# A change to a kernel

A Trainium2 kernel in raw Bass. Each change is traced through the code before it is run; then its result is given, and at the end why.

## The inputs

From the reference program:

~~~python
D_MODEL = 1024
BATCH = 1
SEQ = 512
DEPTH = 2
CTX_LEN = 256
GRID_W = 64
MIX_W = D_MODEL
FOURIER_W = MIX_W // 4
FOURIER_GROUPS = 4
FOURIER_GD = FOURIER_W // FOURIER_GROUPS
POOL_W = MIX_W // 4
POOL_WINDOWS = (2, 4, 8, 16)
POOL_GD = POOL_W // len(POOL_WINDOWS)
ATTN_W = MIX_W - FOURIER_W - POOL_W
QK_DIM = 64
V_DIM = 2 * QK_DIM
N_HEADS = ATTN_W // V_DIM
QK_W = N_HEADS * 2 * QK_DIM
Q_BLOCK = 128
ROPE_THETA = 10000.0
EPS = 1e-6
A_OFF = 0
B_OFF = A_OFF + FOURIER_W
Q_OFF = B_OFF + POOL_W
K_OFF = Q_OFF + QK_W
V_OFF = K_OFF + QK_W
G_OFF = V_OFF + ATTN_W
IN_W = G_OFF + MIX_W
HEAD_DIM = 128
RET_HEADS = D_MODEL // (2 * HEAD_DIM)
RET_DK = HEAD_DIM
RET_DV = HEAD_DIM
HGRN_HEADS = D_MODEL // (2 * HEAD_DIM)
HGRN_DK = HEAD_DIM
HGRN_DV = HEAD_DIM
RET_WIDTH = RET_HEADS * RET_DV
HGRN_WIDTH = HGRN_HEADS * HGRN_DV
MIX_WIDTH = RET_WIDTH + HGRN_WIDTH
RET_QK_W = RET_HEADS * RET_DK
HGRN_QK_W = HGRN_HEADS * HGRN_DK
IN_COLS = sum(SPLIT_SIZES)
D_FF = 2816
def setup_inputs(seed=0):
    out = dict(first_inputs(seed))
    for name, value in second_inputs(seed + 1).items():
        if name != "x":
            out[name + "_2"] = value
    return out
def setup_inputs(seed=0):
    import zlib
    import numpy as np
    out = dict(_drawn_inputs(seed))
    spreads = {}
    factors = {'norm_g': 3.99,
     'qk_norm_g': 8.0,
     'lam_vecs': 4.487,
     'subln_g': 7.383,
     'ret_norm_w_2': 26.189,
     'hgrn_norm_w_2': 27.146,
     'hgrn_lb_logits_2': 8.0,
     'norm1_w_2': 6.784,
     'norm2_w_2': 7.677,
     'ada_b_2': 3.791,
     'conv_b_2': 47.022,
     'final_norm_w_2': 7.33}
    for name, (base, spread) in spreads.items():
        noise = np.random.default_rng([zlib.crc32(name.encode()), seed]).standard_normal(out[name].shape)
        drawn = base * np.exp(spread * noise) if base else spread * noise
        out[name] = jnp.asarray(drawn.astype(out[name].dtype))
    for name, factor in factors.items():
        out[name] = (out[name] * factor).astype(out[name].dtype)
    return out
~~~

## The kernel

This version passes the check below. Parts that the changes do not touch are left out, as marked.

~~~python
import math
from collections import namedtuple
import numpy as np
import concourse.bass as bass
from concourse import mybir
F32 = mybir.dt.float32
F32R = mybir.dt.float32r
BF16 = mybir.dt.bfloat16
I32 = mybir.dt.int32
ALU = mybir.AluOpType
ACT = mybir.ActivationFunctionType
AX = mybir.AxisListType.X
P = 128
D = 1024
KT = D // P
TX = 512
TC = 256
TA = TX + TC
EPS = 1e-6
GRID_W = 64
QK = 64
HEADS = 4
FF = 2816
FFH = FF // P // 2
# ... lines 25 to 30 left out
X_, C_ = slice(0, TX), slice(TX, TA)
HALVES = (slice(0, QK), slice(QK, P))
LENGTHS = (((0, TX), (TX, TC)), ((0, TX),))
# ... lines 34 to 37 left out
SH1, SC1, G1, SH2, SC2, G2 = range(0, 48, 8)
# ... lines 39 to 42 left out
    at, places = 0, {}
# ... lines 44 to 75 left out
    half = np.kron(np.eye(2), np.ones((QK, QK)))
# ... lines 77 to 90 left out
    rows = TX // GRID_W
# ... lines 92 to 124 left out
    for half in LEVELS:
# ... lines 126 to 130 left out
SIGNALS = """
# ... lines 132 to 150 left out
    bound_max bound_exp bounds_ready layer_vectors_ready
    r_rotated r_v_turned r_v_copied r_scored r_decayed r_combined r_stored
# ... lines 153 to 158 stand in the diff
Tile = namedtuple("Tile", "stage n k ring source pair parts evac")
Chunk = namedtuple("Chunk", "place buffer landed free done source conditions outs")
# ... lines 161 to 165 left out
class Kernel:
    def __init__(self, nc, dram):
        self.nc, self.dram = nc, dram
        self.sem = Signals(*(nc.alloc_semaphore(name) for name in SIGNALS))
# ... lines 170 to 183 left out
    def place(self, name, shape, dt=F32, at=None):
        size = 4
        for n in shape[1:]:
            size *= n
        t = self.nc.alloc_sbuf_tensor_at(name, shape, dt, offset=self.top if at is None else at)
        if at is None:
            self.top += (size + 31) // 32 * 32
        return t
    def place_shared(self):
        self.top = 16640
        self.xT = self.place("xT", [P, KT, TA])
# ... lines 195 to 202 left out
        self.small = self.place("small", [P, 64])
        self.roots = self.place("inverse_roots", [P, 48])
        self.ssq = self.place("summed_squares", [P, TA])
        self.lower = self.top
        self.ps = self.nc.alloc_psum_tensor("ps", [P, 8, 512], F32)
# ... lines 208 to 247 left out
        self.conditions = self.place("conditions", [P, 2, D])
# ... lines 249 to 259 left out
    def place_second(self):
# ... lines 261 to 268 left out
        self.h2 = [self.place(f"h_second_{n}", [P, KT, TX], F32R) for n in ("hi", "lo")]
# ... lines 270 to 277 left out
        gates = self.top
# ... lines 279 to 290 left out
        self.conv = self.place("conv", [P, TX], at=base + 2 * FFH * 2048)
        self.actf = self.place("act_value", [P, TX], at=base + 2 * FFH * 2048 + 2048)
# ... lines 293 to 298 stand in the diff
        self.gains2, self.keep = self.small[:, 32:48], self.small[:, 48:52]
        self.bounds = self.small[:, 52:60].rearrange("p (l h) -> p l h", l=2)
# ... lines 301 to 303 left out
    def modulation(self, l, first, n=1):
# ... lines 305 to 309 left out
    def weight_tile(self, name, l, n, first=0, k=KT):
        return self.dram[name][l].rearrange("(k p) n -> p k n", p=P)[:, first:first + k, n * P:(n + 1) * P]
    def plan_tiles(self):
        self.tiles, self.stage_tiles, s = [], {}, self.sem
        only_x = lambda j: [(j, 0, TX)]
        rows = lambda pair: [[x[:, q, :] for q in range(x.shape[1])] for x in pair]
        h, h2, mixed2, act = rows((self.h_hi, self.h_lo)), rows(self.h2), rows(self.mixed), rows((self.act_hi, self.act_lo))
        mixed = [[self.proj_r[:, at[n], :] for n in range(KT)] for at in (GATE_AT, VALUE_AT)]
        def add(stage, n, k, ring, source, pair, parts, evac):
            self.stage_tiles.setdefault(stage, []).append(len(self.tiles))
            self.tiles.append(Tile(stage, n, k, ring, source, pair, parts, evac))
        heads = [tile + r for r in range(HEADS) for tile in (TILE_K, TILE_Q, TILE_V)]
        for l in (0, 1):
            bank = 1
            for n in (*range(TILE_Q), *heads, *range(TILE_G, TILE_G + KT)):
                parts = []
# ... lines 326 to 329 left out
            for n in range(8):
                parts = [((1 if l else 2) * (n % 2) + p, *cut) for p, cut in enumerate(LENGTHS[l])]
                add(("out", l), n, KT, 0, self.weight_tile("w_out", l, n), mixed, parts, "v")
# ... lines 333 to 345 stand in the diff
        counts, halves, occupant = {"a": 0, "v": 0}, 0, {}
        self.part_done, self.part_read, self.bank_free, self.evacuated = [], [], [], []
# ... lines 348 to 362 left out
        self.buffers, self.landed, self.load_after, self.round_after, self.split_after = [], [], [], [], []
        self.split, splits, at = [], [0, 0], {}
# ... lines 365 to 371 stand in the diff
        loads, inside, free = [[0, 0, 0], [0, 0, 0]], {}, []
        for u, t in enumerate(self.tiles):
# ... lines 374 to 398 left out
        first, skips = {"in2": (0, (10, 20)), "out2": (1, ()), "ffn": (0, (20, 21))}[stage[0]]
# ... lines 400 to 403 left out
    def plan_chunks(self):
        self.chunks, self.chunks_done = {}, {}
        done, turns, landed, last = 0, {}, [0, 0], {}
        def beside(stage, i, place, source, conditions, outs):
            nonlocal done
            turn = turns[place] = turns.get(place, -1) + 1
# ... lines 410 to 427 left out
        early = [(0, 16 + c) for c in range(8)] + [(1, c) for c in range(16)]
# ... lines 429 to 456 left out
def round_tile(k, u):
    raw, hi, _ = k.buffers[u]
    k.nc.scalar.wait_ge(*k.landed[u])
    if k.round_after[u]:
        k.nc.scalar.wait_ge(*k.round_after[u])
    k.nc.scalar.activation(hi, raw, ACT.Copy).then_inc(k.sem.weight_rounded, 1)
def split_tile(k, u):
    if k.split[u][0] is not k.sem.weight_split:
        return
    raw, hi, lo = k.buffers[u]
    k.nc.gpsimd.wait_ge(k.sem.weight_rounded, u + 1)
    if k.split_after[u]:
        k.nc.gpsimd.wait_ge(*k.split_after[u])
    k.nc.gpsimd.tensor_tensor(lo, raw, hi.bitcast(F32), ALU.subtract).then_inc(k.sem.weight_split, 1)
def split_tile_vector(k, u):
    if k.split[u][0] is not k.sem.weight_split_v:
        return
    raw, hi, lo = k.buffers[u]
    k.nc.vector.wait_ge(k.sem.weight_rounded, u + 1)
# ... lines 476 to 482 stand in the diff
    if rows[0] == 0:
        tensor.wait_ge(*k.split[u])
        if k.bank_free[u][p]:
            tensor.wait_ge(*k.bank_free[u][p])
    for q in rows:
        if ready:
            ready(q)
        cut = slice(q * P, (q + 1) * P)
        for n, (w, x) in enumerate(((hi, t.pair[0]), (hi, t.pair[1]), (lo, t.pair[0]))):
            last = tensor.matmul(k.ps[:, bank, 0:count], w[:, cut], x[q][:, first:first + count],
# ... lines 493 to 498 stand in the diff
    t, tensor = k.tiles[u], k.nc.tensor
    _, hi, lo = k.buffers[u]
    bank, first, count = t.parts[p]
# ... lines 502 to 519 left out
def multiply_tile(k, u, ready=None, after=None):
    for p in range(len(k.tiles[u].parts)):
        multiply_part(k, u, p, ready, after)
def multiply_staggered(k, u, lags, ready):
    for step in range(KT + lags[-1]):
        for n, lag in enumerate(lags):
            if 0 <= step - lag < KT:
                for p in range(len(k.tiles[u + n].parts)):
                    multiply_rows(k, u + n, p, (step - lag,), ready)
# ... lines 529 to 534 stand in the diff
        if first and i == 0:
            split_tile(k, own[first])
        elif i >= first and (u != own[-1] or then):
            split_tile(k, u + 1)
# ... lines 539 to 558 stand in the diff
            evacuate(u)
# ... lines 560 to 572 stand in the diff
def load_chunks(k, stage, i):
    for c in k.chunks.get((stage, i), ()):
        if c.free:
            k.nc.gpsimd.wait_ge(k.sem.mod_done, c.free)
        k.nc.gpsimd.dma_start(k.mod_places[c.place][1][c.buffer][:, :], c.source).then_inc(c.landed[0], 16)
# ... lines 578 to 580 left out
def sum_chunk(k, c):
    vector, (conditions, w, products) = k.nc.vector, k.mod_places[c.place]
    vector.wait_ge(k.sem.condition_ready, c.conditions)
    vector.wait_ge(*c.landed)
    for n, (v, out, bias) in enumerate(c.outs):
        if c.done + n:
            vector.wait_ge(k.sem.mod_done, c.done + n)
        vector.tensor_tensor_reduce(out=products[:, :], in0=w[c.buffer][:, :], in1=conditions[:, v, :], scale=1.0,
                                    scalar=bias, op0=ALU.mult, op1=ALU.add, accum_out=out).then_inc(k.sem.mod_done, 1)
# ... lines 590 to 592 left out
def scalar_load_condition(k, place, v, which, done=0):
# ... lines 594 to 597 left out
def silu_conditions(k, place, earlier, rows):
    k.nc.scalar.wait_ge(k.sem.condition_landed, 16 * (earlier + len(rows)))
# ... lines 600 to 602 left out
def add_squares(k, x, cut, square, n, apart=True):
    vector = k.nc.vector
    squared = vector.tensor_tensor(square, x, x, ALU.mult)
    if n == KT - 1 and apart:
        squared.then_inc(k.sem.last_squared, 1)
# ... lines 608 to 610 left out
    if n == (KT - 2 if apart else KT - 1):
        added.then_inc(k.sem.squares_summed, 1)
    else:
        settle_vector(k, added)
# ... lines 615 to 620 stand in the diff
def norm_tensor(k, call, t):
    s, tensor = k.sem, k.nc.tensor
    sums = [part[:, q:q + 1] for part in norm_sums(k, call) for q in range(part.shape[1])]
    def add(q, squares, start, stop):
        return tensor.matmul(sums[q], squares[:, q * P:(q + 1) * P], k.ones[:, 0:1], start=start, stop=stop)
    tensor.wait_ge(s.squares_summed, call + 1)
    if call == 0:
        for q in range(6):
            last = add(q, k.ssq, True, True)
    else:
# ... lines 631 to 637 stand in the diff
            add(q, k.ssq, True, False)
            last = add(q, square, False, True)
    last.then_inc(s.norm_summed, 1)
    tensor.wait_ge(s.norm_inverted, call + 1)
    for q in range(t // P):
        over = k.roots[:, q:q + 1].broadcast_to([P, P])
        last = tensor.matmul(spread_roots(k, t)[:, q * P:(q + 1) * P], over, k.ident, start=True, stop=True)
    last.then_inc(s.norm_spread, 1)
def norm_ready(k, call):
    def ready(q):
        n = 3 * call + q // 3 + 1
        if q % 3:
            k.nc.tensor.wait_ge(k.sem.h_low_g, 5 * call + q - q // 3)
        else:
            k.nc.tensor.wait_ge(k.sem.h_low_v, n)
    return ready
def norm_invert(k, call, t):
    vector, roots = k.nc.vector, k.roots[:, 0:t // P]
    vector.wait_ge(k.sem.norm_rooted, call + 1)
    vector.reciprocal(roots, roots).then_inc(k.sem.norm_inverted, 1)
def norm_root(k, call, t):
    scalar = k.nc.scalar
    scalar.activation(k.small[:, 60:61], k.eps[:, 0:1], ACT.Sqrt)
    scalar.wait_ge(k.sem.norm_summed, call + 1)
    at = 0
    for part in norm_sums(k, call):
        n = part.shape[1]
        last = scalar.activation(k.roots[:, at:at + n], part, ACT.Sqrt, bias=k.eps[:, 0:1], scale=1.0 / D)
        at += n
    last.then_inc(k.sem.norm_rooted, 1)
def norm_vector(k, call, t, segments, tmp, h, pair, gains=None):
# ... lines 669 to 673 left out
    def scale(q):
# ... lines 675 to 687 left out
        for first, count, gain, shift in segments:
# ... lines 689 to 700 left out
    for turn in range(KT + 2):
# ... lines 702 to 707 left out
def norm_scalar(k, call, t, segments, tmp, pair, gains=None, third=None):
    s, scalar = k.sem, k.nc.scalar
    norm_root(k, call, t)
    for q in range(KT):
        if gains and q % 4 == 0:
            gains(q // 4)
        if third is not None and q == 2:
            round_tile(k, third)
        scalar.wait_ge(s.normed, 8 * call + q + 1)
        for first, count, gain, shift in segments:
            cut = slice(first, first + count)
            last = scalar.activation(pair[0][:, q, cut], tmp[q % 3][:, cut], ACT.Identity, bias=shift[:, q:q + 1],
                                     scale=gain[:, q:q + 1])
            if first + count < t:
                settle_scalar(k, last)
        last.then_inc(s.h_high, 1)
def norm_gpsimd(k, call, t, h, pair, middle=None, third=None):
    s, gpsimd = k.sem, k.nc.gpsimd
    for q in range(KT):
        if middle and q in (0, 3):
            middle(q // 3)
        if third is not None and q == 3:
            split_tile(k, third)
        if q % 3:
            gpsimd.wait_ge(s.modulated, 8 * call + q + 1)
            gpsimd.wait_ge(s.h_high, 8 * call + q + 1)
            gpsimd.tensor_tensor(pair[1][:, q, 0:t], h[q % 3][:, 0:t], pair[0][:, q, 0:t].bitcast(F32),
                                 ALU.subtract).then_inc(s.h_low_g, 1)
def settle_scalar(k, instruction):
    instruction.then_inc(k.sem.scalar_step, 1)
    k.scalar_steps += 1
    k.nc.scalar.wait_ge(k.sem.scalar_step, k.scalar_steps)
STEPS = 4 * 24
FIRST_LAGS, SECOND_LAGS = (0, 4), (0, 2, 3)
# ... lines 742 to 763 left out
def place_of(k, i, cut=slice(0, TA)):
    return k.proj[:, i, cut]
def key_place(k, h, cut=slice(0, TA)):
    return k.proj[:, 4 + 3 * h, cut]
def query_place(k, h, cut=slice(0, TA)):
# ... lines 769 to 848 left out
    n, tensor, (first, length, g) = k.sem, k.nc.tensor, pool_parts(l)[m]
# ... lines 850 to 854 left out
    n, tensor, at, own = k.sem, k.nc.tensor, HEADS * l + h, k.stage_tiles["in", l]
# ... lines 856 to 897 left out
    n, tensor, at = k.sem, k.nc.tensor, unit(l, h, j)
    first, count = keys_of(j)
    cut = slice(j * P, (j + 1) * P)
# ... lines 901 to 915 left out
        last = tensor.matmul(out, k.a_qz[:, at % 2, m, :], k.proj_r[:, 4 + 3 * h, keys], start=False, stop=True)
# ... lines 917 to 922 left out
        at, (first, count) = unit(l, h, j), keys_of(j)
# ... lines 924 to 932 left out
        at, (first, count) = unit(l, h, j), keys_of(j)
# ... lines 934 to 948 left out
    for heads, _, summed, _, spread in HEAD_GROUPS:
        if summed <= s < summed + len(heads):
            sum_first_head(k, l, heads[s - summed])
        at = s - spread
# ... lines 953 to 964 left out
        at = 6 * (h % 2) + c
        last = tensor.matmul(k.ps[:, 7, at:at + 1], k.head_sq[h % 2][:, c * P:(c + 1) * P], k.ones[:, 0:1], start=True,
                             stop=True)
    last.then_inc(n.head_summed, 1)
def spread_first_head(k, l, h, p, bank):
    n, tensor, (first, count) = k.sem, k.nc.tensor, LENGTHS[l][p]
# ... lines 971 to 974 left out
        at = 6 * (h % 2) + first // P + c
        last = tensor.matmul(k.ps[:, bank, c * P:(c + 1) * P], k.head_roots[:, at:at + 1].broadcast_to([P, P]), k.ident,
                             start=True, stop=True)
    last.then_inc(n.head_spread, 1)
def first_scalar(k, l):
    own = k.stage_tiles["in", l]
# ... lines 981 to 1014 left out
    bank, first, count = t.parts[p]
    product, cut = k.ps[:, bank, 0:count], slice(first, first + count)
# ... lines 1017 to 1028 left out
        at = HEADS * l + h
# ... lines 1030 to 1054 left out
        product = k.ps[:, (2, 5, 6, 3)[s - 11], :]
# ... lines 1056 to 1077 left out
    n, scalar, (first, length, g) = k.sem, k.nc.scalar, pool_parts(l)[m]
# ... lines 1079 to 1082 left out
    n, scalar, at = k.sem, k.nc.scalar, HEADS * l + h
# ... lines 1084 to 1100 left out
    n, scalar, at = k.sem, k.nc.scalar, HEADS * l + h
# ... lines 1102 to 1116 left out
    n, scalar, at = k.sem, k.nc.scalar, unit(l, h, j)
# ... lines 1118 to 1131 left out
        last = vector.tensor_scalar(k.a_qz[other, :, m, :], k.squares[other, 0:2, :], 0.0, None, ALU.mult)
# ... lines 1133 to 1138 left out
        at = unit(l, h, j)
# ... lines 1140 to 1143 left out
        at, (first, count) = unit(l, h, j), keys_of(j)
# ... lines 1145 to 1150 left out
        at, (first, count) = unit(l, h, j), keys_of(j)
# ... lines 1152 to 1162 left out
    for g, (heads, squared, _, rooted, _) in enumerate(HEAD_GROUPS):
# ... lines 1164 to 1181 left out
    roots = roots_of_group(k, g)
# ... lines 1183 to 1190 left out
    own = k.stage_tiles["in", l]
# ... lines 1192 to 1222 left out
    bank, first, count = k.tiles[u].parts[p]
    vector.wait_ge(n.gate_curved, KT * parts_of(0) * l + parts_of(l) * (i - 16) + p + 1)
    place = place_of(k, GATE_AT[i - 16], slice(first, first + count))
# ... lines 1226 to 1230 left out
    first, length, g = pool_parts(l)[m]
    cut, edge = slice(first, first + length), 16
# ... lines 1233 to 1244 left out
    for dst, src, d0, d1, reach, rows in sums:
# ... lines 1246 to 1248 left out
    for rows, src in ((low, 1), (high, 2)):
# ... lines 1250 to 1255 left out
        last = vector.tensor_tensor(mean[rows, g, cut], mean[rows, g, cut], pad[rows, 0, edge:edge + length], ALU.subtract)
# ... lines 1257 to 1260 left out
    n, vector, at = k.sem, k.nc.vector, HEADS * l + h
# ... lines 1262 to 1274 left out
        place, sines = (key_place, query_place)[j](k, h, X_), k.ssq[:, X_]
# ... lines 1276 to 1283 left out
        first, count = LENGTHS[0][j]
        place = key_place(k, h, slice(first, first + count))
# ... lines 1286 to 1289 left out
    n, vector, at, t = k.sem, k.nc.vector, HEADS * l + h, SPAN[l]
# ... lines 1291 to 1301 left out
        for cut in (slice(0, 2 * P), slice(2 * P, t)):
# ... lines 1303 to 1308 left out
    n, vector, at = k.sem, k.nc.vector, unit(l, h, j)
# ... lines 1310 to 1316 left out
    n, vector, at = k.sem, k.nc.vector, unit(l, h, j)
# ... lines 1318 to 1328 left out
    for g, (heads, _, summed, rooted, spread) in enumerate(HEAD_GROUPS):
# ... lines 1330 to 1333 left out
        at = s - spread
# ... lines 1335 to 1340 left out
        totals, at = k.first_sums[:, h, 0:blocks], 6 * (h % 2)
        settle_vector(k, vector.scalar_tensor_tensor(k.head_eps[:, at:at + blocks], totals, EPS, totals, ALU.mult, ALU.mult))
        last = vector.scalar_tensor_tensor(k.head_roots[:, at:at + blocks], k.ps[:, 7, at:at + blocks], 1.0 / P,
                                           k.head_eps[:, at:at + blocks], ALU.mult, ALU.add)
    last.then_inc(n.head_varied, 1)
def invert_first_heads(k, l, g):
    n, vector, roots = k.sem, k.nc.vector, roots_of_group(k, g)
# ... lines 1348 to 1350 left out
    n, vector, (first, count) = k.sem, k.nc.vector, LENGTHS[l][p]
# ... lines 1352 to 1366 left out
    own = k.stage_tiles["in", l]
# ... lines 1368 to 1378 left out
    n, gpsimd, at = k.sem, k.nc.gpsimd, HEADS * l + h
# ... lines 1380 to 1384 left out
        own = HALVES[m]
# ... lines 1386 to 1395 left out
    n, own = k.sem, k.stage_tiles["out", l]
    parts = range(parts_of(l))
    def ready(q):
        k.nc.tensor.wait_ge(n.row_low, KT * l + q + 1)
# ... lines 1400 to 1416 left out
    own = k.stage_tiles["out", l]
# ... lines 1418 to 1432 left out
    own = k.stage_tiles["out", l]
# ... lines 1434 to 1442 left out
    for half in (0, 1):
        rows = slice(half * KT // 2, (half + 1) * KT // 2)
# ... lines 1445 to 1619 left out
def layer_vectors(k, l, j):
    s, vector = k.sem, k.nc.vector
    vector.wait_ge(s.mod_done, k.chunks_done[((("out", 1), ("in2", 0)), (("ffn", 0, 1), ("in2", 1)))[l][j]])
    vector.scalar_tensor_tensor(k.gains2[:, 8 * j:8 * j + 8], k.modulation(l, (SC1, SC2)[j], 8), 1.0,
                                k.column(("norm1_w_2", "norm2_w_2")[j], 8 * l, 8), ALU.add, ALU.mult).then_inc(
        s.layer_vectors_ready, 1)
    if j == 0:
        vector.wait_ge(s.bounds_ready, 1)
        settle_vector(k, vector.tensor_scalar(k.keep, k.bounds[:, l, :], -1.0, 1.0, ALU.mult, ALU.add))
    vector.wait_ge(s.layer_vectors_ready, 2 * l + j + 1)
def second_norm_segments(k, l, j):
    return [(0, TX, k.gains2[:, 8 * j:8 * j + 8], k.modulation(l, (SH1, SH2)[j], 8))]
# ... lines 1632 to 1642 left out
def second_residual(k, l, gate, squares):
    def evacuate(u):
        t, vector = k.tiles[u], k.nc.vector
        x = k.xT[:, t.n, X_]
        vector.wait_ge(k.sem.weight_used, u + 1)
        vector.scalar_tensor_tensor(x, k.ps[:, t.parts[0][0], :], k.modulation(l, gate + t.n), x, ALU.mult,
                                    ALU.add).then_inc(k.sem.evacuated_v, 1)
        if squares:
            vector.wait_ge(*k.evacuated[u])
            add_squares(k, x, X_, k.square2[:, :], t.n)
    return evacuate
# ... lines 1654 to 1656 left out
    return k.masks[first // TC][:, first % TC:first % TC + n]
def level_bank(j):
# ... lines 1659 to 1670 stand in the diff
    if i == 8:
        tensor.wait_ge(s.g_key, at + HEADS)
        tensor.wait_ge(*k.evacuated[own[7]])
# ... lines 1674 to 1678 left out
    if 9 <= i < 13:
        h = i - 9
        tensor.wait_ge(*k.evacuated[own[8 + h]])
# ... lines 1682 to 1686 left out
    if 15 <= i < 27:
        r, step = (i - 15) // 3, (i - 15) % 3
# ... lines 1689 to 1805 left out
    return (n + HEADS) % (2 * HEADS)
# ... lines 1807 to 1814 stand in the diff
            scalar_load_condition(k, 2, 0, 2)
# ... lines 1816 to 1819 left out
def mixer_evacuate(k, l, i):
    s, scalar, u = k.sem, k.nc.scalar, k.stage_tiles["in2", l][i]
    t, at = k.tiles[u], HEADS * l
    product, h = k.ps[:, t.parts[0][0], :], t.n % 4
    scalar.wait_ge(s.weight_used, u + 1)
# ... lines 1825 to 1847 left out
def mixer_scalar_products(k, l, i):
# ... lines 1849 to 1880 left out
    if i in (23, 27):
# ... lines 1882 to 1884 left out
        scalar.activation(k.roots[:, cut], k.ps[:, 2, cut], ACT.Sqrt, bias=k.eps[:, 0:1],
                          scale=1.0 / P).then_inc(s.m_rooted, 1)
# ... lines 1887 to 1892 left out
def square_head(k, n):
    if n >= HEADS:
        k.nc.scalar.wait_ge(k.sem.m_summed, k.heads_before + n - HEADS + 1)
    k.nc.scalar.activation(square_place(k, n), head_value(k, n), ACT.Square).then_inc(k.sem.m_squared, 1)
GATE_ORDER = (4, 5, 6, 7, 0, 1, 2, 3)
def round_head(k, l, n):
    s, scalar = k.sem, k.nc.scalar
    scalar.wait_ge(s.m_gated, 8 * l + GATE_ORDER.index(n) + 1)
    scalar.activation(k.mixed[0][:, head_row(n), :], head_value(k, n), ACT.Copy).then_inc(s.m_high, 1)
def mixer_ready(k, l):
    def ready(q):
        k.nc.tensor.wait_ge(k.sem.m_high, 8 * l + q + 1)
        k.nc.tensor.wait_ge(k.sem.head_low, 8 * l + q + 1)
    return ready
def mixer_vector(k, l):
    s, vector, own, at = k.sem, k.nc.vector, k.stage_tiles["in2", l], HEADS * l
# ... lines 1909 to 1915 stand in the diff
        if i == 8:
# ... lines 1917 to 1931 left out
        if i in (23, 27):
            group = (23, 27).index(i)
            vector.wait_ge(s.m_rooted, 2 * l + group + 1)
            roots = k.roots[:, 16 * group:16 * group + 16]
# ... lines 1936 to 2019 left out
def gate_head(k, l, n):
    s, vector, value, own = k.sem, k.nc.vector, head_value(k, n), k.stage_tiles["in2", l]
    vector.wait_ge(*k.evacuated[own[28 + n if n < HEADS else 20 + n]])
    vector.wait_ge(s.m_scaled, 8 * l + n + 1)
    vector.tensor_tensor(value, value, head_gate(k, n), ALU.mult).then_inc(s.m_gated, 1)
def rest_of_head(k, l, n):
    s, vector, row = k.sem, k.nc.vector, head_row(n)
    vector.wait_ge(s.m_high, 8 * l + GATE_ORDER.index(n) + 1)
    vector.wait_ge(s.m_gated, 8 * l + GATE_ORDER.index(n) + 1)
    vector.tensor_tensor(k.mixed[1][:, row, :], head_value(k, n), k.mixed[0][:, row, :].bitcast(F32),
# ... lines 2030 to 2037 stand in the diff
                scalar.wait_ge(*k.evacuated[u - 1])
            scalar.activation(k.conv[:, :], product, ACT.Identity, bias=k.column("conv_b_2", 22 * l + half * FFH + i),
                              scale=k.column("conv_w_2", 66 * l + 44 + half * FFH + i)).then_inc(s.conv_linear, 1)
        else:
            scalar.wait_ge(*k.evacuated[u - 1])
            scalar.activation(k.conv[:, :], k.conv[:, :], ACT.Silu).then_inc(s.conv_silu, 1)
    return evacuate
def ffn_ready(k, l, half):
    def ready(q):
        k.nc.tensor.wait_ge(k.sem.ffn_low, (2 * l + half) * FFH + q + 1)
    return ready
def ffn_vector(k, l, half):
    s, vector = k.sem, k.nc.vector
    def evacuate(u):
        i, product = k.tiles[u].n, k.ps[:, k.tiles[u].parts[0][0], :]
        n = (2 * l + half) * FFH + i + 1
        if u % 2 == 0:
            tap = lambda j: k.column("conv_w_2", 66 * l + 22 * j + half * FFH + i)
            vector.wait_ge(s.conv_linear, n)
            settle_vector(k, vector.scalar_tensor_tensor(k.conv[:, 1:TX], product[:, 0:TX - 1], tap(1), k.conv[:, 1:TX],
                                                         ALU.mult, ALU.add))
            vector.scalar_tensor_tensor(k.conv[:, 2:TX], product[:, 0:TX - 2], tap(0), k.conv[:, 2:TX], ALU.mult,
                                        ALU.add).then_inc(s.evacuated_v, 1)
        else:
            vector.wait_ge(s.conv_silu, n)
            vector.wait_ge(s.weight_used, u + 1)
            vector.tensor_tensor(k.actf[:, :], k.conv[:, :], product, ALU.mult).then_inc(s.evacuated_v, 1)
            vector.wait_ge(*k.evacuated[u])
            settle_vector(k, vector.tensor_copy(k.act_hi[:, i, :], k.actf[:, :]))
            vector.tensor_tensor(k.act_lo[:, i, :], k.actf[:, :], k.act_hi[:, i, :].bitcast(F32),
                                 ALU.subtract).then_inc(s.ffn_low, 1)
    return evacuate
# ... lines 2070 to 2081 left out
def first_tile(k, stage):
    return k.stage_tiles[stage][0]
def tensor_program(k):
    k.nc.tensor.wait_ge(k.sem.consts_landed, 16)
    for l in range(2):
        norm_tensor(k, l, TA)
        if l == 0:
            first_mod_tensor(k)
# ... lines 2090 to 2102 stand in the diff
    vector = k.nc.vector
    start_vector(k)
    for l in range(2):
# ... lines 2106 to 2109 left out
            bounds_vector(k)
            lam_vector(k)
# ... lines 2112 to 2128 stand in the diff
    start_scalar(k)
    def gains(half):
# ... lines 2131 to 2135 left out
    for l in range(2):
# ... lines 2137 to 2140 left out
            lam_scalar(k)
            bounds_scalar(k)
# ... lines 2143 to 2163 stand in the diff
        if l:
            split_tile(k, first_tile(k, ("in", 1)) + 1)
        norm_gpsimd(k, l, TA, k.norm_h, (k.h_hi, k.h_lo), None if l else lambda u: split_tile(k, u))
# ... lines 2167 to 2181 stand in the diff
    start_sync(k)
    for l in range(2):
# ... lines 2184 to 2209 left out
~~~

## The check

Each version is built for the chip and then run in the instruction-level simulator with its race detector on. The run must end, and the outputs must be finite and agree with the reference within bounds. A version can fail by a data race, a semaphore race, a deadlock, NaN or inf, wrong values, a read of memory that it has not written, or a refusal by the build. The simulator fills memory that was never written with NaN and refuses most reads of bytes that still belong to an earlier tile.

## Change 1, to the kernel above

~~~diff
--- before.py
+++ after.py
@@ -153,6 +153,7 @@
     g_v_turned g_v_copied g_key g_grown g_scored g_taken
     g_near g_near_in g_far_grown g_far g_far_in g_combined g_stored
     conv_linear conv_silu ffn_low
+    early_squared early_high early_low early_summed early_spent early_scaled bias_product bias_reduced bias_summed bias_ready early_moved
     final_scaled
 """.split()
 Signals = namedtuple("Signals", SIGNALS)
@@ -293,6 +294,10 @@
         self.norm_tmp2 = [self.place(f"norm_second_tmp{b}", [P, TX], at=gates + 2048 * b) for b in range(3)]
         self.norm_h2 = [self.place(f"norm_second_h{b}", [P, TX], at=gates + 6144 + 2048 * b) for b in range(3)]
         self.square2 = self.place("square_second", [P, TX], at=gates + 12288)
+        self.early_squares = (self.square2, self.place("early_square", [P, TX], at=gates + 6144))
+        self.bias_products = [self.place(f"bias_products{j}", [P, D], at=gates + 32768 + 4096 * j) for j in (0, 1)]
+        self.bias_sums = self.place("bias_sums", [P, 3, P], at=gates + 41984)
+        self.early_bias = self.small[:, 16:19]
         self.final_y = self.place("final", [P, KT, TX], at=base)
         for tag, at in (("mixer", gates), ("ffn", gates + 16384)):
             self.mod_places.append(self.place_mods(tag, at + 4096, 2, self.place(f"conditions_{tag}", [P, 1, D], at=at)))
@@ -333,13 +338,13 @@
         for l in (0, 1):
             heads = [tile + r for r in range(HEADS) for tile in (RQ, RK, RV)]
             for i, n in enumerate((*range(HF, HI), *range(HQ, HF), *range(HI, HG), *heads, *range(RG, HQ), *range(HG, 32))):
-                add(("in2", l), n, KT, 1, self.weight_tile("w_in_2", l, n), h2, only_x(7 if i == 2 else i % 2), "a")
+                add(("in2", l), n, KT, 1, self.weight_tile("w_in_2", l, n), h2, only_x(EARLY_BANKS[i] if l and i < 3 else 7 if i == 2 else i % 2), "a")
             for n in range(8):
                 add(("out2", l), n, KT, 1, self.weight_tile("w_out_2", l, n), mixed2, only_x(n % 2), "v")
             for half in (0, 1):
                 for i in range(FFH):
                     for j, name in enumerate(("w_gate_2", "w_val_2")):
-                        add(("ffn", l, half), i, KT, 1, self.weight_tile(name, l, half * FFH + i), h2, only_x(7 if half == j == 0 and i == 1 else j), "v")
+                        add(("ffn", l, half), i, KT, 1, self.weight_tile(name, l, half * FFH + i), h2, only_x(EARLY_BANKS[2 * i + j] if half == 0 and 2 * i + j < 3 else j), "v")
                 for n in range(8):
                     add(("down", l, half), n, FFH, 1, self.weight_tile("w_down_2", l, n, half * FFH, FFH), act,
                         only_x(n % 2), "v")
@@ -365,7 +370,7 @@
         for t in self.tiles:
             i = at[t.stage] = at.get(t.stage, -1) + 1
             name = t.stage[0]
-            first = {"in": 3, "in2": 4, "ffn": 0 if t.stage[-1] else 4, "down": 0, "out": 2, "out2": 2}.get(name, KT)
+            first = {"in": 3, "in2": 0 if t.stage[-1] else 4, "ffn": 0, "down": 0, "out": 2, "out2": 2}.get(name, KT)
             by = int(i >= first)
             splits[by] += 1
             self.split.append(((s.weight_split, s.weight_split_v)[by], splits[by]))
@@ -476,7 +481,7 @@
     if k.split_after[u]:
         k.nc.vector.wait_ge(*k.split_after[u])
     k.nc.vector.tensor_tensor(lo, raw, hi.bitcast(F32), ALU.subtract).then_inc(k.sem.weight_split_v, 1)
-def multiply_rows(k, u, p, rows, ready=None, after=None):
+def multiply_rows(k, u, p, rows, ready=None, after=None, spent=None):
     t, tensor = k.tiles[u], k.nc.tensor
     _, hi, lo = k.buffers[u]
     bank, first, count = t.parts[p]
@@ -493,6 +498,8 @@
                                  start=(q == 0 and n == 0), stop=(q == t.k - 1 and n == 2))
         if q == t.k - 1:
             last.then_inc(k.part_done[u][p][0], 1)
+        elif spent:
+            last.then_inc(spent, 1)
         if after:
             after(q)
 def multiply_part(k, u, p, ready=None, after=None):
@@ -529,6 +536,133 @@
 def linear_sync(k, stage, first=0):
     for u in k.stage_tiles[stage][first:]:
         load_tile(k, u)
+EARLY_CALLS = (3, 4, 5)
+EARLY_BANKS = (3, 4, 5)
+EARLIER_LOWS = 9
+EARLY_LAGS = (0, 3, 5)
+EARLY_SUMS, EARLY_SPREAD = 3, 4
+BIAS_ROWS = (5, 6, 7)
+def early(call):
+    return KT * EARLY_CALLS.index(call), 3 * EARLY_CALLS.index(call)
+def early_stage(call):
+    return (("ffn", 0, 0), ("in2", 1), ("ffn", 1, 0))[EARLY_CALLS.index(call)]
+def early_segment(k, call):
+    return second_norm_segments(k, call // 5 if call != 4 else 1, 0 if call == 4 else 1)[0][2:]
+def early_tensor(k, call):
+    s, tensor, own = k.sem, k.nc.tensor, k.stage_tiles[early_stage(call)]
+    rows, biases = early(call)
+    def ready(q):
+        tensor.wait_ge(s.early_low, rows + q + 1)
+    for step in range(KT + EARLY_LAGS[-1]):
+        for n, lag in enumerate(EARLY_LAGS):
+            if 0 <= step - lag < KT:
+                multiply_rows(k, own[n], 0, (step - lag,), ready, None, s.early_spent if n == 2 else None)
+        if step == EARLY_SUMS:
+            tensor.wait_ge(s.early_summed, rows + KT)
+            for q in range(4):
+                last = tensor.matmul(k.ps[:, 2, q:q + 1], k.ssq[:, q * P:(q + 1) * P], k.ones[:, 0:1], start=True, stop=True)
+            last.then_inc(s.norm_summed, 1)
+        if step == EARLY_SPREAD:
+            tensor.wait_ge(s.norm_inverted, call + 1)
+            for q in range(4):
+                over = k.roots[:, q:q + 1].broadcast_to([P, P])
+                last = tensor.matmul(spread_roots(k, TX)[:, q * P:(q + 1) * P], over, k.ident, start=True, stop=True)
+            last.then_inc(s.norm_spread, 1)
+    tensor.wait_ge(s.bias_reduced, biases + 3)
+    for n in range(3):
+        last = tensor.matmul(k.ps[:, 2, 4 + n:5 + n], k.bias_sums[:, n, :], k.ones[:, 0:1], start=True, stop=True)
+    last.then_inc(s.bias_summed, 1)
+def early_ready(k, call):
+    def ready(q):
+        k.nc.tensor.wait_ge(k.sem.h_low_v, EARLIER_LOWS + early(call)[0] + q + 1)
+    return ready
+def early_row_scalar(k, call, stage, n):
+    s, scalar, (rows, _), (gain, _) = k.sem, k.nc.scalar, early(call), early_segment(k, call)
+    x = k.xT[:, n, X_]
+    scalar.wait_ge(*k.evacuated[k.stage_tiles[stage][n]])
+    if n >= 2:
+        scalar.wait_ge(s.early_summed, rows + n - 1)
+    scalar.activation(k.early_squares[n % 2][:, :], x, ACT.Square).then_inc(s.early_squared, 1)
+    scalar.activation(k.h2[0][:, n, :], x, ACT.Copy, scale=gain[:, n:n + 1]).then_inc(s.early_high, 1)
+def early_add_vector(k, call, n):
+    s, vector, rows = k.sem, k.nc.vector, early(call)[0]
+    vector.wait_ge(s.early_squared, rows + n + 1)
+    if n:
+        vector.wait_ge(s.early_summed, rows + n)
+    vector.tensor_tensor(k.ssq[:, X_], k.ssq[:, X_], k.early_squares[n % 2][:, :], ALU.add).then_inc(s.early_summed, 1)
+def early_low_vector(k, call, n):
+    s, vector, rows, (gain, _) = k.sem, k.nc.vector, early(call)[0], early_segment(k, call)
+    vector.wait_ge(s.early_high, rows + n + 1)
+    vector.scalar_tensor_tensor(k.h2[1][:, n, :], k.xT[:, n, X_], gain[:, n:n + 1], k.h2[0][:, n, :].bitcast(F32), ALU.mult,
+                                ALU.subtract).then_inc(s.early_low, 1)
+def bias_scalar(k, call, n):
+    s, scalar, u, (_, shift) = k.sem, k.nc.scalar, k.stage_tiles[early_stage(call)][n], early_segment(k, call)
+    at = early(call)[1] + n
+    scalar.wait_ge(*k.landed[u])
+    if n == 2:
+        scalar.wait_ge(s.bias_reduced, at - 1)
+    for q in range(KT):
+        cut = slice(q * P, (q + 1) * P)
+        last = scalar.activation(k.bias_products[n % 2][:, cut], k.buffers[u][0][:, cut], ACT.Copy, scale=shift[:, q:q + 1])
+    last.then_inc(s.bias_product, 1)
+def bias_vector(k, call, n):
+    s, vector = k.sem, k.nc.vector
+    vector.wait_ge(s.bias_product, early(call)[1] + n + 1)
+    vector.tensor_reduce(k.bias_sums[:, n, :], k.bias_products[n % 2][:, :].rearrange("p (q m) -> p m q", q=KT), AX,
+                         ALU.add).then_inc(s.bias_reduced, 1)
+def early_norm_scalar(k, call, stage):
+    s, scalar, (rows, biases), (_, shift) = k.sem, k.nc.scalar, early(call), early_segment(k, call)
+    own = k.stage_tiles[early_stage(call)]
+    round_tile(k, own[1])
+    early_row_scalar(k, call, stage, KT - 1)
+    round_tile(k, own[2])
+    norm_root(k, call, TX)
+    for q in range(KT):
+        if q == 5:
+            round_tile(k, own[3])
+        scalar.wait_ge(s.normed, 8 * call + q + 1)
+        if q == KT - 1:
+            scalar.wait_ge(s.weight_used, own[2] + 1)
+        else:
+            scalar.wait_ge(s.early_spent, (KT - 1) * rows // KT + q + 1)
+        scalar.activation(k.h2[0][:, q, :], k.norm_tmp2[q % 3][:, :], ACT.Identity, bias=shift[:, q:q + 1]).then_inc(
+            s.h_high, 1)
+    scalar.activation(k.ssq[:, X_], spread_roots(k, TX), ACT.Copy).then_inc(s.early_moved, 1)
+    scalar.wait_ge(s.bias_summed, biases // 3 + 1)
+    scalar.activation(k.early_bias, k.ps[:, 2, 4:7], ACT.Copy).then_inc(s.bias_ready, 1)
+def early_norm_vector(k, call):
+    s, vector, (rows, biases), (gain, shift) = k.sem, k.nc.vector, early(call), early_segment(k, call)
+    own = k.stage_tiles[early_stage(call)]
+    split_tile_vector(k, own[1])
+    early_add_vector(k, call, KT - 1)
+    early_low_vector(k, call, KT - 1)
+    split_tile_vector(k, own[2])
+    norm_invert(k, call, TX)
+    vector.wait_ge(s.norm_spread, call + 1)
+    for turn in range(KT + 2):
+        if turn < KT:
+            if turn >= 3:
+                vector.wait_ge(s.h_low_v, EARLIER_LOWS + rows + turn - 2)
+            vector.scalar_tensor_tensor(k.norm_tmp2[turn % 3][:, :], k.xT[:, turn, X_], gain[:, turn:turn + 1],
+                                        spread_roots(k, TX), ALU.mult, ALU.mult).then_inc(s.normed, 1)
+        if turn >= 2:
+            q = turn - 2
+            vector.wait_ge(s.normed, 8 * call + q + 1)
+            vector.wait_ge(s.h_high, 8 * call + q + 1)
+            vector.scalar_tensor_tensor(k.h2[1][:, q, :], k.norm_tmp2[q % 3][:, :], shift[:, q:q + 1],
+                                        k.h2[0][:, q, :].bitcast(F32), ALU.add, ALU.subtract).then_inc(s.h_low_v, 1)
+    split_tile_vector(k, own[3])
+    vector.wait_ge(s.early_moved, biases // 3 + 1)
+    for n in range(3):
+        product = k.ps[:, k.tiles[own[n]].parts[0][0], :]
+        vector.wait_ge(s.weight_used, own[n] + 1)
+        vector.tensor_tensor(product, product, k.ssq[:, X_], ALU.mult).then_inc(s.early_scaled, 1)
+def finish_early(k, call, n):
+    s, scalar, biases = k.sem, k.nc.scalar, early(call)[1]
+    product = k.ps[:, k.tiles[k.stage_tiles[early_stage(call)][n]].parts[0][0], :]
+    scalar.wait_ge(s.bias_ready, biases // 3 + 1)
+    scalar.wait_ge(s.early_scaled, biases + n + 1)
+    settle_scalar(k, scalar.activation(product, product, ACT.Identity, bias=k.early_bias[:, n:n + 1]))
 def linear_gpsimd(k, stage, then, first=0):
     own = k.stage_tiles[stage]
     for i, u in enumerate(own):
@@ -539,20 +673,23 @@
         if i == 1:
             k.nc.gpsimd.wait_ge(*k.evacuated[own[0]])
         load_chunks(k, stage, i + 1)
-def linear_tensor(k, stage, ready=None, staggered=()):
-    own = k.stage_tiles[stage]
-    if staggered:
-        multiply_staggered(k, own[0], staggered, ready)
+def linear_tensor(k, stage, ready=None, call=None):
+    own, first = k.stage_tiles[stage], 0 if call is None else 3
+    if first:
+        early_tensor(k, call)
     for i, u in enumerate(own):
-        if i >= len(staggered):
-            multiply_tile(k, u, ready if i == 0 else None)
-def linear_scalar(k, stage, then, evacuate=None, conditions=None, first=0):
+        if i >= first:
+            multiply_tile(k, u, ready if i == first else None)
+def linear_scalar(k, stage, then, evacuate=None, conditions=None, first=0, call=None):
     own = k.stage_tiles[stage]
     for i, u in enumerate(own):
-        if first and i == 0:
-            round_tile(k, own[first])
-        elif i >= first and (u != own[-1] or then):
+        if i >= first and (u != own[-1] or then):
             round_tile(k, u + 1)
+        if call is not None:
+            if i:
+                early_row_scalar(k, call, stage, i - 1)
+            if i in BIAS_ROWS:
+                bias_scalar(k, call, BIAS_ROWS.index(i))
         if conditions and i == 3:
             silu_conditions(k, *conditions, (0,))
         if evacuate:
@@ -560,13 +697,21 @@
         if conditions and i == 1:
             k.nc.scalar.wait_ge(k.sem.weight_used, own[0] + 1)
             scalar_load_condition(k, conditions[0], 0, 2)
-def linear_vector(k, stage, evacuate=None, last=None):
+def linear_vector(k, stage, evacuate=None, last=None, first=0, call=None):
     own = k.stage_tiles[stage]
     for i, u in enumerate(own):
         if last and u == own[-1]:
             last()
-        if u + 1 < len(k.tiles):
+        if i >= first and u + 1 < len(k.tiles):
             split_tile_vector(k, u + 1)
+        if call is not None:
+            if i:
+                early_add_vector(k, call, i - 1)
+                early_low_vector(k, call, i - 1)
+            if i > BIAS_ROWS[0]:
+                bias_vector(k, call, BIAS_ROWS.index(i) - 1)
+            if i == BIAS_ROWS[2]:
+                bias_vector(k, call, 2)
         if evacuate:
             evacuate(u)
         sum_chunks(k, stage, i)
@@ -615,6 +760,8 @@
 def norm_sums(k, call):
     if call == 0:
         return [k.ps[:, 6, 0:6]]
+    if call in EARLY_CALLS:
+        return [k.ps[:, 2, 0:4]]
     return [k.ps[:, 4:8, 0], k.ps[:, 4:6, 1]] if call == 1 else [k.ps[:, 2:6, 0]]
 def spread_roots(k, t):
     return k.banks(4, t) if t > TX else k.banks(6, t)
@@ -631,7 +778,7 @@
         square = k.square if call == 1 else k.square2
         for q in range(4):
             add(q, k.ssq, True, False)
-        tensor.wait_ge(s.last_squared, call)
+        tensor.wait_ge(s.last_squared, 3 if call == 6 else call)
         for q in range(4):
             last = add(q, square, False, True)
         for q in range(4, t // P):
@@ -1659,12 +1806,16 @@
     return 2 + 2 * (j % 2)
 def right_half(x, half):
     return x.rearrange("p (b t) -> p b t", t=2 * half)[:, :, half:]
-def mixer_tensor(k, l, ready):
+def mixer_tensor(k, l):
     own = k.stage_tiles["in2", l]
-    multiply_staggered(k, own[0], SECOND_LAGS, ready)
+    if l:
+        early_tensor(k, 4)
+    else:
+        multiply_staggered(k, own[0], SECOND_LAGS, norm_ready(k, 2))
     for i, u in enumerate(own):
         if i >= len(SECOND_LAGS):
-            multiply_tile(k, u, None, lambda q: q == 3 and mixer_tensor_middle(k, l, i))
+            multiply_tile(k, u, early_ready(k, 4) if l and i == 3 else None,
+                          lambda q: q == 3 and mixer_tensor_middle(k, l, i))
             mixer_tensor_end(k, l, i)
 def mixer_tensor_middle(k, l, i):
     s, tensor, own, at = k.sem, k.nc.tensor, k.stage_tiles["in2", l], HEADS * l
@@ -1807,8 +1958,12 @@
 def mixer_scalar(k, l):
     own = k.stage_tiles["in2", l]
     for i, u in enumerate(own):
-        if i == 0 or i >= len(SECOND_LAGS):
-            round_tile(k, (u if i else own[len(SECOND_LAGS) - 1]) + 1)
+        if i >= len(SECOND_LAGS):
+            round_tile(k, u + 1)
+        elif i == 0 and l == 0:
+            round_tile(k, own[len(SECOND_LAGS)])
+        if l and i < 3:
+            finish_early(k, 4, i)
         mixer_scalar_products(k, l, i)
         mixer_evacuate(k, l, i)
         if i == 0:
@@ -1909,7 +2064,7 @@
     vector.wait_ge(s.second_tables_landed, 80)
     settle_vector(k, vector.memset(k.g_diag[:, :], 0.0))
     for i in range(len(own)):
-        if i + 1 < len(own):
+        if i + 1 < len(own) and (l == 0 or i >= 3):
             split_tile_vector(k, own[i + 1])
         if 1 <= i < 5:
             decay_keys(k, l, i - 1)
@@ -2030,8 +2185,11 @@
                          ALU.subtract).then_inc(s.head_low, 1)
 def ffn_scalar(k, l, half):
     s, scalar = k.sem, k.nc.scalar
+    own = k.stage_tiles["ffn", l, half]
     def evacuate(u):
         i, product = k.tiles[u].n, k.ps[:, k.tiles[u].parts[0][0], :]
+        if half == 0 and u < own[3]:
+            finish_early(k, 3 + 2 * l, u - own[0])
         if u % 2 == 0:
             scalar.wait_ge(s.weight_used, u + 1)
             if i:
@@ -2090,13 +2248,12 @@
         first_tensor(k, l, norm_ready(k, l))
         first_out_tensor(k, l)
     for l in range(2):
-        norm_tensor(k, 2 + 2 * l, TX)
-        mixer_tensor(k, l, norm_ready(k, 2 + 2 * l))
+        if l == 0:
+            norm_tensor(k, 2, TX)
+        mixer_tensor(k, l)
         linear_tensor(k, ("out2", l), mixer_ready(k, l))
-        norm_tensor(k, 3 + 2 * l, TX)
         for half in (0, 1):
-            linear_tensor(k, ("ffn", l, half), norm_ready(k, 3 + 2 * l) if half == 0 else None,
-                          () if half else SECOND_LAGS)
+            linear_tensor(k, ("ffn", l, half), None if half else early_ready(k, 3 + 2 * l), None if half else 3 + 2 * l)
             linear_tensor(k, ("down", l, half), ffn_ready(k, l, half))
     norm_tensor(k, 6, TX)
 def vector_program(k):
@@ -2112,17 +2269,23 @@
         first_vector(k, l)
         first_out_vector(k, l)
     for l in range(2):
-        norm_vector(k, 2 + 2 * l, TX, second_norm_segments(k, l, 0), k.norm_tmp2, k.norm_h2, k.h2)
+        if l:
+            early_norm_vector(k, 4)
+        else:
+            norm_vector(k, 2, TX, second_norm_segments(k, 0, 0), k.norm_tmp2, k.norm_h2, k.h2)
         mixer_vector(k, l)
         settle_vector(k, vector.memset(k.ssq[:, X_], 0.0))
-        linear_vector(k, ("out2", l), second_residual(k, l, G1, True), lambda: layer_vectors(k, l, 1))
-        norm_vector(k, 3 + 2 * l, TX, second_norm_segments(k, l, 1), k.norm_tmp2, k.norm_h2, k.h2)
+        layer_vectors(k, l, 1)
+        linear_vector(k, ("out2", l), second_residual(k, l, G1, False), call=3 + 2 * l)
+        early_norm_vector(k, 3 + 2 * l)
         for half in (0, 1):
-            linear_vector(k, ("ffn", l, half), ffn_vector(k, l, half))
+            linear_vector(k, ("ffn", l, half), ffn_vector(k, l, half), first=0 if half else 3)
             if half:
                 settle_vector(k, vector.memset(k.ssq[:, X_], 0.0))
-            linear_vector(k, ("down", l, half), second_residual(k, l, G2, half == 1),
-                          (lambda: layer_vectors(k, 1, 0)) if l == 0 and half else None)
+            if half and l == 0:
+                layer_vectors(k, 1, 0)
+            linear_vector(k, ("down", l, half), second_residual(k, l, G2, half == 1 and l == 1),
+                          call=4 if half == 1 and l == 0 else None)
     norm_invert(k, 6, TX)
     final_vector(k)
 def scalar_program(k):
@@ -2143,21 +2306,23 @@
         first_scalar(k, l)
         first_out_scalar(k, l)
     for l in range(2):
-        round_tile(k, first_tile(k, ("in2", l)))
-        round_tile(k, first_tile(k, ("in2", l)) + 1)
-        k.nc.scalar.wait_ge(k.sem.layer_vectors_ready, 2 * l + 1)
-        norm_scalar(k, 2 + 2 * l, TX, second_norm_segments(k, l, 0), k.norm_tmp2, k.h2, None,
-                    first_tile(k, ("in2", l)) + 2)
+        if l:
+            early_norm_scalar(k, 4, ("down", 0, 1))
+        else:
+            round_tile(k, first_tile(k, ("in2", 0)))
+            round_tile(k, first_tile(k, ("in2", 0)) + 1)
+            k.nc.scalar.wait_ge(k.sem.layer_vectors_ready, 1)
+            norm_scalar(k, 2, TX, second_norm_segments(k, 0, 0), k.norm_tmp2, k.h2, None, first_tile(k, ("in2", 0)) + 2)
         k.heads_before = 8 * l
         mixer_scalar(k, l)
-        linear_scalar(k, ("out2", l), True)
-        round_tile(k, first_tile(k, ("ffn", l, 0)) + 1)
         k.nc.scalar.wait_ge(k.sem.layer_vectors_ready, 2 * l + 2)
-        norm_scalar(k, 3 + 2 * l, TX, second_norm_segments(k, l, 1), k.norm_tmp2, k.h2, None,
-                    first_tile(k, ("ffn", l, 0)) + 2)
+        linear_scalar(k, ("out2", l), True, call=3 + 2 * l)
+        early_norm_scalar(k, 3 + 2 * l, ("out2", l))
         for half in (0, 1):
             linear_scalar(k, ("ffn", l, half), True, ffn_scalar(k, l, half), None if half else (3, 4 + 2 * l), 0 if half else 3)
-            linear_scalar(k, ("down", l, half), half == 0)
+            if half and l == 0:
+                k.nc.scalar.wait_ge(k.sem.layer_vectors_ready, 3)
+            linear_scalar(k, ("down", l, half), half == 0 or l == 0, call=4 if half == 1 and l == 0 else None)
     norm_root(k, 6, TX)
 def gpsimd_program(k):
     for l in range(2):
@@ -2167,15 +2332,14 @@
         first_gpsimd(k, l)
         first_out_gpsimd(k, l)
     for l in range(2):
-        split_tile(k, first_tile(k, ("in2", l)))
-        split_tile(k, first_tile(k, ("in2", l)) + 1)
-        norm_gpsimd(k, 2 + 2 * l, TX, k.norm_h2, k.h2, None, first_tile(k, ("in2", l)) + 2)
-        linear_gpsimd(k, ("in2", l), True, 3)
+        if l == 0:
+            split_tile(k, first_tile(k, ("in2", 0)))
+            split_tile(k, first_tile(k, ("in2", 0)) + 1)
+            norm_gpsimd(k, 2, TX, k.norm_h2, k.h2, None, first_tile(k, ("in2", 0)) + 2)
+        linear_gpsimd(k, ("in2", l), True, 0 if l else 3)
         linear_gpsimd(k, ("out2", l), True)
-        split_tile(k, first_tile(k, ("ffn", l, 0)) + 1)
-        norm_gpsimd(k, 3 + 2 * l, TX, k.norm_h2, k.h2, None, first_tile(k, ("ffn", l, 0)) + 2)
         for half in (0, 1):
-            linear_gpsimd(k, ("ffn", l, half), True, 0 if half else 3)
+            linear_gpsimd(k, ("ffn", l, half), True)
             linear_gpsimd(k, ("down", l, half), half == 0)
 def sync_program(k):
     sync = k.nc.sync
~~~

### Trace

**1. Hunks in order.**
- Signals: eleven new names.
- `place_second`: `early_squares`, `bias_products`, `bias_sums` in the `gates` area; `early_bias` in `small[:, 16:19]`.
- Tile plan: banks 3, 4, 5 for the first three tiles of `in2` layer 1 and of `ffn` half 0. The split table moves these tiles to Vector.
- `multiply_rows`: optional `spent` increment.
- New `early_*`, `bias_*` and `finish_early` functions for calls 3, 4, 5.
- `linear_*`: a `call` argument, and staggering dropped.
- `norm_sums`: bank 2 for early calls.
- `norm_tensor`: `last_squared` wait becomes 3 for call 6.
- `mixer_*`, `ffn_scalar`: early path.
- Five engine programs: `norm_*` for calls 3, 4, 5 replaced, and `squares` mostly False.

**2. Algebra.** Early rows are h = gain·x, without root or shift. Tiles 0 to 2 multiply these, Vector multiplies the product by the spread roots in `ssq`, and Scalar adds `early_bias`. The bias is the sum over k of w·shift: `bias_products` per row block q, reduced over q into [P, 128], then summed over partitions by a matmul against ones. That gives W·(root·gain·x + shift). Tiles from 3 onward use the full rows rewritten in `h2`. The values are consistent.

**3. Can `h2` be overwritten too soon?** The tile with n == 2 has lag 5, so it is the last reader of each row. It increments `early_spent` for q 0 to 6, seven per call. Scalar waits for `(KT - 1) * rows // KT + q + 1`: call 3 gives 1..7, call 4 gives 8..14, call 5 gives 15..21. Row 7 waits on `weight_used`, own[2] + 1. Vector rewrites `h2[1]` only after `h_high`, so it is behind the same wait. Closed.

**4. Count of `h_low_v`.** Calls 0, 1, 2 use q = 0, 3, 6 on Vector, three each, so 9 = `EARLIER_LOWS`. Early calls add eight each. Call 3 row 0 is 10; `early_ready` waits 9 + 0 + 0 + 1 = 10. At turn 3 the reuse of tmp[0] waits for 10, made at turn 2. For call 5 rows is 16, and its last value is 33. These agree. `h_high` and `normed` go on by eight per call, matching `8 * call`.

**5. Bank 2 and bank 6.** Sums go to 2[0:4], Scalar roots them, Vector inverts, and Tensor waits `norm_inverted` at step 4 before any bias matmul into 2[4:7]. Scalar reads 4:7 after `bias_summed`. Bank 6 is read by Vector on turns 0 to 7. Scalar's copy of it comes after its wait for `normed` at 8·call + 8, which every one of those reads precedes. No collision there.

**6. `ssq` reuse.** Scalar overwrites `ssq` with roots after `norm_summed`, hence after the matmuls read it. Vector multiplies after `early_moved`. Both PSUM operands of `product = product * ssq` are the same tensor with one PSUM input and one SBUF input, which is legal. `finish_early` waits `early_scaled` and settles before the ordinary evacuation. Closed.

**7. Does `early_tensor` circularly wait?** At step 3 it needs `early_summed` rows + 8. The last square needs the evacuation of tile 7 of the preceding stage, which Tensor has already multiplied. At step 4 `norm_inverted` needs Vector past the splits of own[1] and own[2], whose rounds Scalar issues before `norm_root`. Scalar's waits at q use `early_spent`, which Tensor reaches without `h_high`. The `bias_reduced` wait (biases + 3) is met in row 7 of the preceding stage. No cycle is printed; ring waits in `round_after` and `load_after` are in left-out lines.

**8. `layer_vectors`.** Index [l][1] for l = 0 is ("in2", 0), done in `mixer_vector`. [1][0] is ("ffn", 0, 1), done before `down` half 1. Scalar waits 2, 3, 4 at the matching places. Fine.

**9. Removed `add_squares`: what goes with it?** `add_squares` increments `last_squared` at n = 7 and `squares_summed` at n = 6 (apart). Before the change, the calls had one `squares_summed` each: the start for call 0, first out of layers 0 and 1 for calls 1 and 2, then `out2` 0, `down` (0,1), `out2` 1, `down` (1,1) for calls 3, 4, 5, 6. Seven in all.

After the change, `second_residual(k, l, G1, False)` removes calls 3 and 5, and `half == 1 and l == 1` removes call 4. Only `down` (1,1) still calls `add_squares`. The early path increments `early_summed`, not `squares_summed`. The total is therefore 1 + 1 + 1 + 1 = 4.

**10. Who waits on it?** `norm_tensor(k, 6, TX)` remains at the end of `tensor_program`. Its first wait is `tensor.wait_ge(s.squares_summed, call + 1)`, that is 7. The diff touches this function only at `tensor.wait_ge(s.last_squared, 3 if call == 6 else call)`. That edit shows the renumbering: `last_squared` had one per call from call 1, and now calls 1, 2, 6 make 3. The sister count would be 4, yet its wait is still 7. Does another printed line increment `squares_summed`? Only `added.then_inc(k.sem.squares_summed, 1)`. Left-out lines of `start_vector` and `first_out_vector` fed calls 0 to 2, whose waits of 1, 2, 3 fit one each; three surplus increments there would make those waits pass early.

So Tensor stops at 7 with the semaphore at 4. `norm_root(k, 6, TX)` waits `norm_summed` 7, which is never given; Vector stops at `norm_rooted`; `final_vector` never runs.

**11. Anything met earlier?** Overlap in `gates`: squares start after tile 0 of `out2` is evacuated, when all `mixed` rows exist and the gates and values are spent. The condition chunk areas overlap the same region, but their schedule is left out. Banks 3 to 5: mixer products there were consumed before `mixed` was complete, and Tensor passes `out2` first. `bias_scalar` reads raw buffers after `landed`, before that tile is split. No sure race is visible.

**12. Weighing.** The fault certain on every schedule is the final norm's wait for seven `squares_summed` increments when four are made. A possible aliasing race in unseen chunk plans ranks below it. The forecast is a hang at the final norm.

Verdict before the run: it deadlocks (chance of passing: 5 in 100).

### Result

The version deadlocked.

~~~text
DeadlockException: Deadlock detected!
simulate(): machine quiescent with 47 timeline(s) still parked — deadlock:
  core 0 I-12337: parked on SemWait { wait: SyncWait { sync_type: semaphore, id: 152, ant_name: Some("squares_summed"), wait_mode: sem_ge_imm, wait_value: Some(7), wait_reg: None }, receive_overhead_ns: 29 }
  core 0 I-15080: parked on SemWait { wait: SyncWait { sync_type: semaphore, id: 154, ant_name: Some("norm_summed"), wait_mode: sem_ge_imm, wait_value: Some(7), wait_reg: None }, receive_overhead_ns: 8 }
  core 0 I-19148: parked on SemWait { wait: SyncWait { sync_type: semaphore, id: 155, ant_name: Some("norm_rooted"), wait_mode: sem_ge_imm, wait_value: Some(7), wait_reg: None }, receive_overhead_ns: 7 }
[cut]
~~~

## Trying a fix

Step 10 found this fault. I-12337 is parked on `squares_summed` at 7, the wait of call 6; `norm_summed` 7 and `norm_rooted` 7 follow from it. The message is cut. The repair must supply the threshold 4 for call 6 alone, since calls 0 to 2 still match `call + 1`.

~~~diff
--- before.py
+++ after.py
@@ -771,5 +771,5 @@
     def add(q, squares, start, stop):
         return tensor.matmul(sums[q], squares[:, q * P:(q + 1) * P], k.ones[:, 0:1], start=start, stop=stop)
-    tensor.wait_ge(s.squares_summed, call + 1)
+    tensor.wait_ge(s.squares_summed, 4 if call == 6 else call + 1)
     if call == 0:
         for q in range(6):
~~~

Calls 0, 1 and 2 keep the waits 1, 2 and 3, and the last `down` stage supplies the fourth increment, so Tensor reaches the final sums and `norm_summed` comes to 7. The `last_squared` wait is already 3. The remaining risk is `final_vector`, in left-out lines, which could hold an old count, and wrong values or a race that the hang kept from showing. The early path's arithmetic and counts agreed in the trace, so a pass is likely. Chance of passing: 82 in 100.

The patched version passed the check.

The passing run confirms that call 6's wait for seven increments, of which the program makes only four, was the fault and that no second one showed in the simulator; the patched version was not run on a chip. The patch cures: call 6 still waits for its own complete `ssq`. It adds no order and gives up no part of the change. The match of calls 0 to 2 was a guess at left-out lines; the run supports it. No other printed wait needs the edit.

## Why change 1 failed

A wait for at least a count needs increments that add up to that count on the path that remains. This rule comes from the code and the message. Before the change, calls 3, 4 and 5 each went through `add_squares`, so an absolute wait of `call + 1` was met. The Trainium skill's page on debugging hangs names unsatisfiable semaphore waits as a cause, so a chip would likely hang as well; not run.

The trace in hindsight. The forecast was right, by the right cause. Steps 9 and 10 decided it: four increments against a wait for 7, with the `last_squared` edit beside it as the clue. The run with only that threshold changed bears them out.

Step 1 is incomplete where "The split table moves these tiles to Vector" refers to the first three: the start index falls from 4 to 0, so four tiles per stage move. Step 1 is false in "Five engine programs": the diff changes the tensor, vector, scalar and gpsimd programs, and `sync_program` appears only as context. Step 9's "Only `down` (1,1) still calls `add_squares`" holds for the second part's stages; its total of 4 counts the earlier calls too.

The one-each count for calls 0 to 2 rests on left-out lines. Step 11 rested on left-out chunk plans; the passing run supports it in the simulator only.

To carry over. When a change moves some calls of a numbered routine to a new path with new semaphores, recount every semaphore the old path incremented and compare the total with each absolute wait value in the calls that remain.
